# A change to a kernel

A Trainium2 kernel in raw Bass. Each change is traced through the code before it is run; then its result is given, and at the end why.

## The inputs

From the reference program:

~~~python
D_MODEL = 1024
BATCH = 1
SEQ = 512
DEPTH = 1
HEAD_DIM = 64
RWKV_HEADS = 16
RWKV_DIM = RWKV_HEADS * HEAD_DIM
DECAY_LORA = 64
AAA_LORA = 64
GATE_LORA = 160
GN_EPS = HEAD_DIM * 1e-5
RWKV_IN = 3 * RWKV_DIM + DECAY_LORA + AAA_LORA + GATE_LORA
DIL_GROUPS = ((128, 1), (512, 4), (2048, 16))
HEADS_PER_GROUP = 4
ATTN_HEADS = 3 * HEADS_PER_GROUP
ATTN_DIM = ATTN_HEADS * HEAD_DIM
ATTN_OUT_DIM = HEADS_PER_GROUP * HEAD_DIM
IN_SPLITS = (RWKV_DIM, RWKV_DIM, RWKV_DIM, DECAY_LORA, AAA_LORA, GATE_LORA,
             ATTN_DIM, ATTN_DIM, ATTN_DIM, D_MODEL, D_MODEL)
N_IN = RWKV_IN + 3 * ATTN_DIM + 2 * D_MODEL
MEM_LEN = 256
XATTN_HEADS = 4
XATTN_HEAD_DIM = D_MODEL // XATTN_HEADS
FFN_DIM = 4 * D_MODEL
NORM_EPS = 1e-6
DEPTH_2 = 2
F_WIDTH = D_MODEL
F_GROUP_DIM = 128
F_GROUPS = F_WIDTH // F_GROUP_DIM
RET_HEADS = 4
RET_DK = D_MODEL // RET_HEADS
RET_DV = D_MODEL // RET_HEADS
RET_QK = RET_HEADS * RET_DK
RET_V = RET_HEADS * RET_DV
CHUNK = 128
N_MOD = 6
def setup_inputs(seed=0):
    out = dict(first_inputs(seed))
    for name, value in second_inputs(seed + 1).items():
        if name != "x":
            out[name + "_2"] = value
    return out
def setup_inputs(seed=0):
    import zlib
    import numpy as np
    out = dict(_drawn_inputs(seed))
    spreads = {}
    factors = {'norm_mix_g': 3.945,
     'w2': 3.452,
     'a0': 4.133,
     'k_k': 5.35,
     'k_a': 3.173,
     'gn_w': 8.0,
     'gn_b': 8.0,
     'norm_x_g': 8.0,
     'norm_mem_g': 8.0,
     'norm_ffn_g': 3.089,
     'norm1_g_2': 7.319,
     'norm2_g_2': 6.045,
     'conv_b_2': 6.457,
     'final_g_2': 2.843}
    for name, (base, spread) in spreads.items():
        noise = np.random.default_rng([zlib.crc32(name.encode()), seed]).standard_normal(out[name].shape)
        drawn = base * np.exp(spread * noise) if base else spread * noise
        out[name] = __import__('jax').numpy.asarray(drawn.astype(out[name].dtype))
    for name, factor in factors.items():
        out[name] = (out[name] * factor).astype(out[name].dtype)
    return out
~~~

## The kernel

This version passes the check below. Parts that the changes do not touch are left out, as marked.

~~~python
import itertools
from contextlib import ExitStack
import numpy as np
import concourse.bass as bass
from concourse import mybir
P = 128
F32 = mybir.dt.float32
F32R = mybir.dt.float32r
ALU = mybir.AluOpType
ACT = mybir.ActivationFunctionType
AX_X = mybir.AxisListType.X
D = 1024
S = 512
M = 256
KT = D // P
TC = S // P
CH = 64
NC = S // CH
PAIRS = 8
# ... lines 20 to 26 left out
TAIL, W2 = 4, S // 2
BANKS = 4
ARENA = 20128
UNIT = 1024
ADA = 48
# ... lines 32 to 52 left out
HALF_WAVES = S // 2 + 1
EVEN = HALF_WAVES + 1
WAVES = P + 2
# ... lines 56 to 61 left out
class Plan:
    def __init__(self):
        self.tiles, self.stages, self.source, self.conv, self.splits, self.gates = [], {}, [], [], {}, {}
# ... lines 65 to 91 left out
        for which, j in order:
# ... lines 93 to 101 left out
        def add(at, key, weight, col, src, order=range(KT)):
# ... lines 103 to 145 left out
    def split(self, name, buf, n, free_after, but=0):
        self.splits[name] = (len(self.conv), len(self.conv) + n)
        for j in range(n):
            self.conv.append((buf, j, self.stages[free_after][1] - but if free_after else 0, slice(0, S)))
    def split_halves(self, name, buf, free_after):
        self.splits[name] = (len(self.conv), len(self.conv) + 2 * KT)
        for h in range(2):
            for j in range(KT):
                self.conv.append((buf, j, self.stages[free_after][1] if h else 0, slice(W2 * h, W2 * (h + 1))))
# ... lines 155 to 187 left out
    before = "x_out"
# ... lines 189 to 192 left out
        before = f"down{c}"
# ... lines 194 to 207 left out
        before = f"ret_out{l}"
# ... lines 209 to 215 left out
def build_program(nc, plan, ap, out):
    tiles, stages, conv, splits = plan.tiles, plan.stages, plan.conv, plan.splits
# ... lines 218 to 220 left out
        for i, (u, _, _) in enumerate(T["blocks"]):
# ... lines 222 to 231 left out
    with ctx:
# ... lines 233 to 235 left out
        def sem(name):
            if name not in sems:
                sems[name] = ctx.enter_context(nc.semaphore(name))
            return sems[name]
# ... lines 240 to 244 left out
        acts = {"A2": sb("act2", [P, 2, KT, S], F32R), "A1": sb("act1", [P, 2, KT, S], F32R)}
# ... lines 246 to 250 left out
        tmp = sb("tmp", [P, 2, S])
        with nc.sbuf_tensor("squares_r", [P, TC, 256], F32R) as squares_r:
            pass
        squares = sb("squares", [P, 2, S])
        square_sum = sb("square_sum", [P, S])
# ... lines 256 to 262 left out
        banks = [psum[:, i, :] for i in range(8)]
        free_at = [0]
        def take(*shape):
            n = 1
            for x in shape:
                n *= x
            a = arena[:, free_at[0]:free_at[0] + n]
            free_at[0] += n
            assert free_at[0] <= ARENA, (free_at[0], ARENA)
            if len(shape) == 2:
                return a.rearrange("p (a b) -> p a b", b=shape[1])
            if len(shape) == 3:
                return a.rearrange("p (a b c) -> p a b c", b=shape[1], c=shape[2])
            return a
# ... lines 277 to 344 left out
        XPT_HI, XPT_LO = acts["YA"][:, 0], acts["YA"][:, 1]
# ... lines 346 to 349 left out
        ADA_W = take(4, UNIT)
        ADA_SUM = take(2, UNIT)
# ... lines 352 to 355 left out
        waves_at = [0]
        def waves(n, rows=P):
            waves_at[0] += n
# ... lines 359 to 370 stand in the diff
        W_SUMS = take(2, UNIT)
        NYQUIST_AT = free_at[0]
        take(EVEN)
# ... lines 374 to 382 stand in the diff
        free_at[0] = base
        COS = reset
        SIN = take(S)
# ... lines 386 to 400 left out
        RQ_HI, RK_HI = acts["YA"][:, 0], acts["YA"][:, 1]
        RV_HI = squares_r[:, :, :]
        RP_HI = acts["A2"][:, :, KT - 2:KT, :]
# ... lines 404 to 414 left out
        both_gains = small[:, 2 * ADA + 72:2 * ADA + 80]
        spare = small[:, 4 * ADA - 1:4 * ADA]
        half_k_a, rest_k_a = small[:, 0:KT], small[:, KT:2 * KT]
        def shifts_of(l, i):
            return mods[:, ADA * l + 24 * i:ADA * l + 24 * i + KT]
# ... lines 420 to 433 left out
        NOW = list(range(stages["qk1"][0], stages["v1"][1])), list(range(stages["lora"][0], stages["rkv0"][1]))
# ... lines 435 to 522 left out
        def beside(p):
            if p + 2 < PAIRS:
                return list(range(*stages[f"rkv{p + 2}"]))
            t = stages["gate_a"][0] + 4 * (p + 2 - PAIRS)
            return list(range(t, t + 4))
        NORMS = ["mix", "mem", "x", "ffn", "final", "n2_0", "n1_1", "n2_1", "out"]
        CLOSED = {"final": f"down{len(chunks_of(FF1)) - 1}"}
        for l in range(LAYERS):
            CLOSED[f"n2_{l}"] = f"out{l}"
            CLOSED["out" if l == LAYERS - 1 else f"n1_{l + 1}"] = f"ff_out{l}_{len(chunks_of(FF2)) - 1}"
# ... lines 533 to 540 left out
        def half_cols(h):
            return slice(W2 * h, W2 * (h + 1))
# ... lines 543 to 546 left out
        def split_source(q, cols):
            if conv[q][3] == slice(0, S):
                return tmp[:, q % 2, cols]
            return normalised_half(q)
        def raw_free(eng, u):
            if u in SUM_UNITS:
                eng.wait_ge(sem("w_summed"), SUM_UNITS.index(u) + 1)
            else:
                low_made(eng, u)
# ... lines 556 to 562 stand in the diff
        def half_requests(name):
            t = stages[CLOSED[name]][1] - 1
            n = TC if name == "final" else TC // 2
# ... lines 566 to 571 left out
        for p in range(PAIRS):
            last = stages[f"rkv{p + 1}"][1] - 1 if p + 1 < PAIRS else stages["gate_a"][0] + 3
            REQUESTS += [(last, 2 * TC)] * (p > 0) + [(last, 2 * TC, 3)] * (p + 1 < PAIRS)
        REQUESTS += [(stages["gate_a"][1] - 1, 2 * TC)]
        REQUESTS += [(stages["mix_out"][0] + 4, M // P), (stages["mem_k"][0] + 4, TC), (stages["up0"][0] + 2, TC, 2)]
        REQUESTS += half_requests("final")
        for l in range(LAYERS):
            if l:
                REQUESTS += half_requests(f"n1_{l}")
# ... lines 581 to 586 left out
        LAST_INVERSE = tmp[:, 0, half_cols(0)]
# ... lines 588 to 623 left out
        def _(pool):
            done = [0]
            def low_weights(end):
                for u in range(done[0], min(end, n_units)):
# ... lines 628 to 633 left out
                    for c in range(0, UNIT, UNIT // 4):
# ... lines 635 to 637 left out
                        ins = nc.gpsimd.tensor_tensor(w_lo[:, k, cols], weights_of(u)[:, cols], w_hi[:, k, cols].bitcast(F32),
# ... lines 639 to 661 left out
        def _(pe):
            seen = {"low": 0, "weights": 0, "folded": 0, "spectrum": 0}
            def tile(t, first_conv, n=S, only=None, half=None, norm=None, scaled=True, inside=None):
                T = tiles[t]
                if T["previous"] is not None and not only and half != 1:
                    evacuated(pe, T["previous"])
                if norm and half == 1 and not only:
                    pe.wait_ge(sem("half_taken"), half_tile(norm, t - stages[CLOSED[norm]][0]) + 1)
# ... lines 670 to 673 left out
                for i, (u, col, k) in enumerate(T["blocks"]):
# ... lines 675 to 688 left out
                    first, last = i == 0, i == len(T["blocks"]) - 1
# ... lines 690 to 731 left out
            def fourier_tile(i):
# ... lines 733 to 754 left out
                nc.tensor.matmul(even[:, 0:EVEN], NYQUIST_W[:, P * j:P * (j + 1)], NYQUIST, start=False, stop=True).then_inc(
                    sem("tile_done"), 1)
            requests = [0]
            def sum_last(name, n=S):
# ... lines 759 to 762 left out
                for c in range(n // P):
                    cols = slice(c * P, (c + 1) * P)
                    nc.tensor.matmul(banks[5][:, c:c + 1], square_sum[:, cols], ones[:, 0:1], start=(c == 0), stop=False,
                                     skip_group_check=True)
# ... lines 767 to 855 left out
            def spread_residual():
# ... lines 857 to 860 left out
                mm.then_inc(sem("residual_spread"), 1)
# ... lines 862 to 1333 left out
            for c, _ in enumerate(chunks_of(FF1)):
                for name, split in ((f"up{c}", "n_ffn"), (f"down{c}", f"hidden{c}")):
# ... lines 1336 to 1350 left out
                    if name == CLOSED["final"]:
                        closing(name, split, "final", opened, conditioning)
# ... lines 1353 to 1356 left out
            for l in range(LAYERS):
                t0 = stages[f"fourier_in{l}"][0]
                def fourier_features(p):
# ... lines 1360 to 1367 left out
                    for o, rows in ((banks[4][:, 0:WAVES], slice(0, P)), (banks[4][:, WAVES:2 * WAVES], slice(P, 2 * P)),
                                    (banks[4][0:1, 2 * WAVES:3 * WAVES], slice(2 * P, 2 * P + 1))):
                        nc.tensor.matmul(o, x[:, rows], COS_FEATURE, start=True, stop=False)
                        nc.tensor.matmul(o, X_MIDDLE[0:KT, rows], MIDDLE_FEATURE[p], start=False, stop=True)
                    for b in range(2):
# ... lines 1373 to 1382 stand in the diff
                    if n == 0:
                        pe.wait_ge(sem("residual_copied"), 1)
# ... lines 1385 to 1397 stand in the diff
                for j in (3, 4):
                    gate_tile(f"fourier_out{l}", f"n1_{l}", j)
                folded_tile(l, "middle")
# ... lines 1401 to 1405 left out
                gate_tile(f"fourier_out{l}", f"n1_{l}", 5)
# ... lines 1407 to 1415 left out
                gate_tile(f"fourier_out{l}", f"n1_{l}", 6, range(KT // 2))
                fourier_features(3)
                gate_tile(f"fourier_out{l}", f"n1_{l}", 6, range(KT // 2, KT))
                fourier_tokens(3)
                fourier_nyquist()
                gated_stage(f"fourier_out{l}", f"n1_{l}", None)
                def head_tiles(hd, what):
                    for t in range(*stages[f"ret_{what}{l}_{hd}"]):
                        tile(t, splits[f"n1_{l}"][0])
# ... lines 1425 to 1490 left out
        def _(act):
            ahead = [0]
            counts = {}
            def done(ins, signal, wait=False):
                counts[signal] = counts.get(signal, 0) + 1
                ins.then_inc(sem(signal), 1)
                if wait:
                    act.wait_ge(sem(signal), counts[signal])
            def follow(t):
                T = tiles[t]
                again = T["rows"] and tiles[t + 1]["blocks"][0][0] == T["blocks"][0][0]
                last = min(max(u for u, _, _ in T["blocks"]) + (0 if again else 3), n_units - 1)
                if t == len(tiles) - 1:
                    last = n_units - 1
                cast_to(last)
            def cast_to(last):
                while ahead[0] <= last:
# ... lines 1508 to 1516 left out
                    nc.scalar.copy(w_hi[:, k, :], weights_of(u)).then_inc(sem("w_high"), 1)
                    ahead[0] += 1
            def take_tile(t, dst, n=S, func=ACT.Copy, scale=1.0, b0=0):
                if t not in NOW[0] and t not in NOW[1] and not tiles[t]["rows"]:
                    follow(t)
                tile_done(act, t)
                nc.scalar.activation(dst, banks[bank_of(t)][:, 0:n], func, scale=scale).then_inc(
                    sem(f"bank_free{bank_of(t)}"), 1)
            def take_high(t, dst, n=S, scale=1.0):
                if not tiles[t]["rows"]:
                    follow(t)
                tile_done(act, t)
                nc.scalar.activation(dst, banks[bank_of(t)][:, 0:n], ACT.Copy, scale=scale).then_inc(sem("xa_high"), 1)
            def high(q, shift=None, src=None):
# ... lines 1531 to 1538 left out
                ins.then_inc(sem("high_done"), 1)
# ... lines 1540 to 1555 left out
            def scaled_square(j, s, cols):
                if s >= 2:
                    act.wait_ge(sem("scaled_sq_used"), s - 1)
                nc.scalar.activation(scaled_squares[:, s % 2, cols], H[:, j, cols], ACT.Square,
                                     scale=prm("g_final", j)).then_inc(sem("scaled_sq_ready"), 1)
            def square_half(name, j, h):
# ... lines 1562 to 1569 left out
                if name == "final":
                    scaled_square(j, s - squares_before(name), half_cols(h))
            def closing(name, following=None):
                t0 = stages[CLOSED[name]][0]
                for j in range(FULL):
# ... lines 1575 to 1577 left out
                    if name == "final":
                        scaled_square(j, j, slice(0, S))
                follow(t0 + FULL)
                for j in range(FULL, KT):
                    square_half(name, j, 0)
                    cast_to(tiles[t0 + KT - 1]["blocks"][-1][0])
                    if following:
                        cast_opening(following, spare_slots(name))
# ... lines 1586 to 1598 stand in the diff
                cast_opening(following, 5)
            for i, (a, b) in enumerate(X_PARTS[0:2]):
                act.dma_start(H[:, a:b, :], ap["x"][:, a:b, :]).then_inc(sem(f"ld_x{i}"), 16)
            act.wait_ge(sem("warm_ready"), 1)
            done(nc.scalar.activation(squares[:, 1, 0:8], tmp[:, 0, 0:8], ACT.Identity), "table_loaded", wait=True)
            act.wait_ge(sem("ld_gain"), 16)
            for j in range(KT):
# ... lines 1606 to 1608 left out
                done(nc.scalar.activation(acts["A2"][:, 0, j, :], H[:, j, :], ACT.Identity, scale=prm("g_mix", j)), "x_high")
                if j == 1:
                    act.wait_ge(sem("w_landed0"), 16)
                    nc.scalar.copy(w_hi[:, 0, UNIT // 2:UNIT], w_raw[:, 0, UNIT // 2:UNIT]).then_inc(sem("w_high"), 1)
# ... lines 1613 to 1625 left out
            def take_operand(t):
# ... lines 1627 to 1630 left out
                else:
                    take_tile(t, QK[:, 6 * half + j, :], scale=0.125 if j < 3 else 1.0)
# ... lines 1633 to 1640 left out
            def take_slot(it, part):
                for t in slot_tiles(it, part):
                    first = KT * (NOW[0] + NOW[1]).index(t)
                    if t < stages["lora"][0]:
                        if tiles[t]["rows"]:
# ... lines 1646 to 1687 left out
            def half_tanh(name, p, dst, bias):
                side_made(act, name, p)
                nc.scalar.activation(dst, banks[7][:], ACT.Tanh, bias=half_bias[:, bias + p:bias + p + 1],
                                     scale=0.5).then_inc(sem("side_emptied"), 1)
# ... lines 1692 to 1722 left out
            done(nc.scalar.copy(HEADS_R, heads), "heads_rounded", wait=True)
            high_products(0)
            for p in range(PAIRS):
# ... lines 1726 to 1744 left out
                def next_rates():
# ... lines 1746 to 1748 left out
                    nc.scalar.activation(A_, z[:, 1, :], ACT.Tanh, bias=half_bias[:, 9 + p:10 + p],
                                         scale=0.5).then_inc(sem("rw_emptied_a"), 1)
# ... lines 1751 to 1787 left out
                if p:
                    side_made(act, "zg", p - 1)
                    nc.scalar.copy(GATE, banks[7][:]).then_inc(sem("side_emptied"), 1)
# ... lines 1791 to 1861 left out
            def take_memory(t):
                T = tiles[t]
# ... lines 1864 to 1882 left out
            for hd in range(XH):
# ... lines 1884 to 1894 left out
                for m in range(2):
                    done(nc.scalar.copy(XPT_HI[:, m, :], banks[6 + m][:]), "x_turned")
# ... lines 1897 to 1902 left out
            done(nc.scalar.activation(c_act, prm("c", 0, ADA_CHUNKS), ACT.Silu), "c_ready")
            for j in range(KT):
# ... lines 1905 to 1908 left out
                nc.scalar.activation(acts["A1"][:, 0, j, :], H[:, j, :], ACT.Identity, scale=prm("g_ffn", j)).then_inc(
                    sem("high_done"), 1)
                square("ffn", j, H[:, j, :])
            cast_opening("up0", 5)
            for c, _ in enumerate(chunks_of(FF1)):
                q = splits[f"hidden{c}"][0]
                t0, t1 = stages[f"up{c}"]
                for t in range(t0, t1):
# ... lines 1917 to 1920 left out
                    nc.scalar.activation(tmp[:, (q + t - t0) % 2, :], RELU[:, i % 2, :], ACT.Square).then_inc(
                        sem("tmp_ready"), 1)
                    high(q + t - t0)
                if CLOSED["final"] == f"down{c}":
                    closing("final", "fourier_in0")
                else:
                    for t in range(*stages[f"down{c}"]):
                        follow(t)
            for l in range(LAYERS):
# ... lines 1930 to 1945 stand in the diff
                    take_tile(plan.gates[f"fourier_out{l}"][0][j], MERGED[:, j, :], func=ACT.Sigmoid)
                def take_folded(what):
                    t = plan.folded[l][what]
# ... lines 1949 to 1951 left out
                    if what == "middle":
                        ins = nc.scalar.copy(X_MIDDLE[0:KT, 0:HALF_WAVES], b[0:KT, 0:HALF_WAVES])
                    else:
# ... lines 1955 to 1957 left out
                        if what[0] == "even":
                            ins = nc.scalar.copy(XC[:, p % 2, 0:HALF_WAVES], b[:, 0:HALF_WAVES])
                        else:
                            ins = nc.scalar.copy(XS[:, p % 2, 1:S // 2], b[:, 1:S // 2])
                    ins.then_inc(sem(f"bank_free{bank_of(t)}"), 1)
                def take_features(p):
                    n = KT // 2 * l + p
                    act.wait_ge(sem("f_feat"), n + 1)
                    if n >= 2:
                        act.wait_ge(sem("f_made"), n - 1)
                    x = banks[4][:, 0:2 * WAVES].rearrange("p (b f) -> p b f", f=WAVES)
                    y = banks[4][0:1, 2 * WAVES:3 * WAVES]
# ... lines 1970 to 1982 stand in the diff
                take_folded(("even", 1))
                take_features(0)
                take_folded(("odd", 1))
                take_gate(5)
# ... lines 1987 to 1996 left out
                take_gate(6)
                high_spectrum(3)
                act.wait_ge(sem("f_nyquist"), l + 1)
                for i in (0, 2):
                    done(nc.scalar.copy(NYQUIST[32 * i:32 * i + KT, 0:HALF_WAVES], banks[4][0:KT, 0:HALF_WAVES]), "f_rows_high")
                for j in range(KT):
                    follow(FOURIER_TILES[KT * l + j])
                    tile_done(act, FOURIER_TILES[KT * l + j])
                    done(nc.scalar.copy(UF[:, j % 2, 1:S // 2], banks[5 + j % 2][:, 1:S // 2]), "odd_copied")
                    if j == 3:
                        take_gate(7)
                def take_values(hd):
# ... lines 2009 to 2011 left out
                    last = tiles[t0]["blocks"][-1][0]
                    for t in range(t0, t0 + TC):
                        c = t - t0
                        cast_to(last + (0, 1, 1, 2)[c])
                        tile_done(act, t)
                        for i, values in enumerate((RV, RV_NEXT)):
                            src, shift = banks[bank_of(t)][:, 256 * i:256 * (i + 1)], ret_shift[:, TC * i + c:TC * i + c + 1]
# ... lines 2019 to 2114 left out
            nc.scalar.copy(LAST_INVERSE, banks[6][:, half_cols(0)]).then_inc(sem("inverse_copied"), 1)
# ... lines 2116 to 2119 left out
        def _(dve):
            counts = {}
            V_ = nc.vector
            def do(ins, signal="vector_step", value=None):
                if value is None:
                    value = counts[signal] = counts.get(signal, 0) + 1
                ins.then_inc(sem(signal), 1)
                dve.wait_ge(sem(signal), value)
# ... lines 2128 to 2138 left out
            def low(q, shift=None, src=None):
# ... lines 2140 to 2142 left out
                dve.wait_ge(sem("high_done"), q + 1)
# ... lines 2144 to 2217 left out
            def add_half(name, j, h, scale):
# ... lines 2219 to 2224 left out
                ins = (V_.tensor_tensor(x, x, y, ALU.add) if scale is None else
                       V_.scalar_tensor_tensor(x, y, scale, x, ALU.mult, ALU.add))
                do(ins, *((f"bank_free{bank_of(t)}", tiles[t]["use"]) if h else ("half_taken", half_tile(name, j) + 1)))
            def closing(name, scale, behind=lambda j: None):
                t0 = stages[CLOSED[name]][0]
                for j in range(FULL + 1):
                    if j:
                        add_squares(name, j - 1)
                        if name == "final":
                            add_scaled(j - 1, slice(0, S))
                    if j < FULL:
                        add_to_h(t0 + j, j, scale(j))
                    else:
                        add_half(name, FULL, 0, scale(FULL))
                    behind(j)
                for j in range(FULL + 1, KT):
                    add_half(name, j, 0, scale(j))
                    add_half_squares(name, j - 1, 0)
                    behind(j)
                add_half_squares(name, KT - 1, 0)
                half_statistic(name, 0)
                add_half(name, FULL, 1, scale(FULL))
                spread_of(name)
            def last_half(name, i, scale):
                for j in range(FULL + 1, KT):
                    if i == late_at(name)[j - FULL - 1]:
                        add_half_squares(name, j - 1, 1)
                        add_half(name, j, 1, scale(j))
                if i == stat_at(name):
                    half_statistic(name, 1)
                if i == KT:
# ... lines 2256 to 2262 stand in the diff
                    for i in range(at[0], end):
                        low(q0 + i, None if shifts is None else shifts[:, i % KT:i % KT + 1])
                    at[0] = max(at[0], end)
                for i in range(2 * KT):
                    last_half(name, i, scale)
                    if i in LATE_AT:
                        lows(i)
# ... lines 2270 to 2278 stand in the diff
                statistic(banks[5][:, 0:n // P], D, n // P, EPS)
                beside()
                spread_out()
            def scaled_by(dst, src, g, signal, n=S):
                do(V_.scalar_tensor_tensor(dst, src, g, banks[4][:, 0:n], ALU.mult, ALU.mult), signal)
            def add_to_h(t, j, scale=None):
                if scale is None:
                    take_tile(t, lambda b: V_.tensor_tensor(H[:, j, :], H[:, j, :], b[:], ALU.add))
                else:
                    take_tile(t, lambda b: V_.scalar_tensor_tensor(H[:, j, :], b[:], scale, H[:, j, :], ALU.mult,
                                                                   ALU.add))
            do(V_.memset(tmp[:, 0, :], 0.0), "warm_ready")
            dve.wait_ge(sem("w_landed0"), 16)
            do(V_.tensor_copy(w_hi[:, 0, 0:UNIT // 2], w_raw[:, 0, 0:UNIT // 2]), "first_high")
            dve.wait_ge(sem("ld_gain"), 16)
            for j in range(KT):
                dve.wait_ge(sem("x_high"), j + 1)
                do(V_.scalar_tensor_tensor(acts["A2"][:, 1, j, :], H[:, j, :], prm("g_mix", j),
                                           acts["A2"][:, 0, j, :].bitcast(F32), ALU.mult, ALU.subtract), "x_low")
# ... lines 2298 to 2300 left out
            def normalised(j, d):
                scaled_by(d, H[:, j, :], prm("g_mix", j), "tmp_ready")
                if j == 1:
                    do(V_.tensor_copy(square_sum[:], banks[4][:]))
# ... lines 2305 to 2307 left out
            def query_or_key(scale):
                i = taken[0]
                taken[0] += 1
                take_tile(stages["qk0"][0] + i, lambda b: V_.scalar_tensor_tensor(
                    QK[:, i, :], b[:], scale, square_sum[:], ALU.mult, ALU.mult))
# ... lines 2313 to 2327 left out
            def shift(t, i, mu, dst):
# ... lines 2329 to 2334 left out
            def shifts(p, which):
# ... lines 2336 to 2496 left out
            for p in range(PAIRS):
# ... lines 2498 to 2518 left out
                def scanned(c):
                    last = c == NC - 2
# ... lines 2521 to 2720 left out
            def weighted_low(j):
                dve.wait_ge(sem("high_done"), splits["n_ffn"][0] + j + 1)
# ... lines 2723 to 2751 left out
            for c, _ in enumerate(chunks_of(FF1)):
# ... lines 2753 to 2759 left out
                def behind(j):
                    modulate(16 * c + 8 + j)
                    l = 16 * c + 8 + j - (ADA_SPAN + ADA_LATE + 2)
                    if 0 <= l < LAYERS:
                        dve.wait_ge(sem("ada_summed"), ADA_BLOCKS)
                        do(V_.tensor_tensor(mods[:, ADA * l:ADA * (l + 1)], banks[6][:, ADA * l:ADA * (l + 1)],
                                            prm(f"ada_b{l}", 0, ADA), ALU.add))
                        for i in range(2):
                            do(V_.scalar_tensor_tensor(scaled[:, 16 * l + 8 * i:16 * l + 8 * i + 8],
                                                       mods[:, ADA * l + 24 * i + 8:ADA * l + 24 * i + 16], 1.0,
                                                       prm(f"norm{i + 1}_{l}", 0, 8), ALU.add, ALU.mult))
                    if l == LAYERS:
                        do(V_.tensor_tensor(both_gains, scaled[:, 0:KT], prm("g_final", 0, KT), ALU.mult))
                if CLOSED["final"] == f"down{c}":
                    closing("final", lambda j: None, behind)
                else:
                    for j in range(KT):
                        add_to_h(stages[f"down{c}"][0] + j, j)
                        behind(j)
            for l in range(LAYERS):
                def mod(which, j):
                    return mods[:, ADA * l + 8 * which + j:ADA * l + 8 * which + j + 1]
# ... lines 2782 to 2798 stand in the diff
                                        ALU.subtract), "nf_low")
                def sums_free(i):
                    if i >= 2:
                        low_made(dve, SUM_UNITS[i - 2])
                def input_sums(p):
                    i = (KT + KT // 2) * l + p
                    u = SUM_UNITS[i]
                    for v in (u, u + 1):
                        dve.wait_ge(sem(f"w_landed{v % RAWS}"), 16 * (v // RAWS + 1))
                    sums_free(i)
                    x, y = w_raw[:, u % RAWS, :], w_raw[:, (u + 1) % RAWS, :]
                    do(V_.tensor_tensor(W_SUMS[:, i % 2, :], x, y, ALU.add))
                    do(V_.tensor_tensor(y, x, y, ALU.subtract), "w_summed")
                def output_sums(j):
                    i = (KT + KT // 2) * l + KT // 2 + j
                    u = SUM_UNITS[i]
                    dve.wait_ge(sem(f"w_landed{u % RAWS}"), 16 * (u // RAWS + 1))
                    sums_free(i)
# ... lines 2817 to 2836 stand in the diff
                    do(V_.tensor_tensor(spectrum[:, 1, p, :], banks[6 + p % 2][:], spectrum[:, 0, p, :].bitcast(F32),
                                        ALU.subtract), "f_low")
                def residual(j):
                    if l == 0:
                        dve.wait_ge(sem("residual_copied"), 1)
                        do(V_.scalar_tensor_tensor(H[:, j, :], H[:, j, :], prm("g_final", j), square_sum[:], ALU.mult,
                                                   ALU.mult))
                do(V_.memset(NYQUIST.bitcast(F32), 0.0), "f_zeroed")
                do(V_.memset(UF[:, :, 0:1], 0.0))
                do(V_.memset(UF[:, :, S // 2:HALF_WAVES], 0.0))
                input_sums(1)
# ... lines 2848 to 2857 stand in the diff
                low_spectrum(0)
                residual(4)
                residual(5)
# ... lines 2861 to 2869 left out
                do(V_.tensor_tensor(NYQUIST[32:32 + KT, 0:HALF_WAVES], banks[4][0:KT, 0:HALF_WAVES],
                                    NYQUIST[0:KT, 0:HALF_WAVES].bitcast(F32), ALU.subtract), "f_rows")
                ahead = {0: (3,), 2: (4,), 3: (5,), 4: (6, 7)}
                for j in range(KT):
# ... lines 2874 to 2878 left out
                    do(V_.tensor_tensor(JOINED[:, 0:HALF_WAVES], even[:, 0:HALF_WAVES], odd[:, 0:HALF_WAVES], ALU.add))
                    do(V_.tensor_tensor(JOINED[:, HALF_WAVES:S], even[:, 255:0:-1], odd[:, 255:0:-1], ALU.subtract),
# ... lines 2881 to 2883 left out
                def rotate(hd, what, dst):
# ... lines 2885 to 2889 left out
                    do(V_.tensor_tensor(dst[:, 0, :], ROT[:, 0, :], ROT[:, 1, :], ALU.subtract))
# ... lines 2891 to 2978 left out
def constant_arrays():
# ... lines 2980 to 2992 left out
    for l in range(1, 6):
        b = 2 ** l
        levels.append((pos[:, None] // (2 * b) == s[None, :] // (2 * b)) & (pos[:, None] % (2 * b) >= b)
# ... lines 2996 to 2998 left out
    tables["reset"] = np.broadcast_to(np.arange(S) % CH != 0, (P, S))
    tables["quads"] = i[:, None] // ADA_ROWS == np.arange(ADA_GROUPS)[None, :]
    table = np.concatenate([np.asarray(tables[n], f) for n, _ in TABLE], 1)
    far = 1e30
    steps = i[:, None] + P - np.arange(2 * P)[None, :]
    dist = [np.where((steps >= 0) & (steps <= P), steps, far)]
    steps = i[:, None] + 3 * P - np.arange(4 * P)[None, :]
    for dilation in (4, 16):
        dist.append(np.where((steps >= 0) & (steps % dilation == 0), steps, far))
    dist = np.concatenate(dist, 1).astype(f)
    def sequence_waves(t, s):
        a = 2 * np.pi * (np.outer(t, s) % S) / S
        return [np.cos(a) / np.sqrt(S), -np.sin(a) / np.sqrt(S)]
# ... lines 3012 to 3017 left out
    a = 2 * np.pi * (np.outer(np.arange(CH + 1), np.arange(CH + 1)) % P) / P
    dft = [beside_each_other(np.cos(a[0:CH]) / np.sqrt(P), WAVES), beside_each_other(np.sin(a[0:CH]) / np.sqrt(P), P)]
    for p in range(KT // 2):
        middle = np.zeros((P, WAVES))
        for g in range(2):
            middle[2 * p + g, CH * g:CH * (g + 1)] = np.cos(a[CH, 0:CH]) / np.sqrt(P)
# ... lines 3024 to 3031 stand in the diff
    strips = []
    d = np.arange(896)[None, :] - 384 - i[:, None]
    for h in range(XH):
        fwd, bwd = np.log1p(-2.0 ** (-5.0 - h)), np.log1p(-2.0 ** (-5.5 - h))
        strips.append(np.exp(np.where(d >= 0, fwd * d, -bwd * d)) / 16)
    return dict(table=table, dist=dist, dft=np.concatenate(dft, 1).astype(f), rotary=rotary,
# ... lines 3038 to 3044 left out
def lay_out(inputs, plan):
# ... lines 3046 to 3048 left out
    thrice = np.concatenate([np.arange(3360), np.arange(3328, 3360), np.arange(3328, 3360)])
    names["w_in_lora"] = pad_to(w_in[:, :, thrice[3072:]], 384)
    order = np.concatenate([np.arange(P) + 1024 * s + P * p for p in range(PAIRS) for s in range(3)])
    names["w_in_pair"] = w_in[:, :, order]
    group = [np.arange(P) + P * (2 * g + half) for half in range(2) for g in range(3)]
# ... lines 3054 to 3056 left out
    first = np.concatenate([P * g + np.arange(CH) for g in range(KT)])
    second = np.concatenate([P * g + np.append(CH, P - np.arange(1, CH)) for g in range(KT)])
    names["w_fourier_2"] = x["w_fourier_2"][:, np.concatenate([first, second]), :]
    names["w_fourier_2"][:, KT * CH + CH * np.arange(KT), :] = 0
    nyquist = np.zeros((LAYERS, P, UNIT), x["w_fourier_2"].dtype)
    for i in range(3):
        nyquist[:, 32 * i:32 * i + KT, :] = x["w_fourier_2"][:, P * np.arange(KT) + CH, :]
# ... lines 3064 to 3121 left out
~~~

## The check

Each version is built for the chip and then run in the instruction-level simulator with its race detector on. The run must end, and the outputs must be finite and agree with the reference within bounds. A version can fail by a data race, a semaphore race, a deadlock, NaN or inf, wrong values, a read of memory that it has not written, or a refusal by the build. The simulator fills memory that was never written with NaN and refuses most reads of bytes that still belong to an earlier tile.

## Change 1, to the kernel above

~~~diff
--- before.py
+++ after.py
@@ -359,12 +359,12 @@
             return DFT[0:rows, waves_at[0] - n:waves_at[0]]
         COS_FEATURE, SIN_FEATURE = waves(WAVES), waves(P)
         MIDDLE_FEATURE = [waves(WAVES, KT) for _ in range(KT // 2)]
-        COS_TOKEN, SIN_TOKEN = [waves(HALF_WAVES) for _ in range(2)], [waves(S // 2 - 1) for _ in range(2)]
-        LAST_TOKEN = waves(HALF_WAVES, 1)
+        COS_TOKEN = [waves(HALF_WAVES) for _ in range(2)]
+        LAST_AND_SIN, SIN_TOKEN = waves(S), waves(S // 2 - 1)
+        LAST_TOKEN = LAST_AND_SIN[0:1, 0:HALF_WAVES]
         XC, XS = take(2, EVEN), take(2, S // 2)
         X_MIDDLE = take(EVEN)
         PF = squares[:].rearrange("p a (i f) -> p a i f", f=P)
-        PF_LAST = take(2, P)
         PF_TOP = take(2, KT)
         PF_TOP_LAST = take(KT)
         TWICE = take(KT)
@@ -374,9 +374,8 @@
         NYQUIST = arena_r[:, NYQUIST_AT:NYQUIST_AT + EVEN]
         NYQUIST_W = acts["YA"][:, 0].rearrange("p a s -> p (a s)")
         SPECTRUM_AT = free_at[0]
-        FIRST_HALF = take(KT, W2)
-        nyquist_raw = take(UNIT)
-        take(2 * (KT // 2) * S - KT * W2 - UNIT)
+        FIRST_HALF, SECOND_HALF = take(KT, W2 + 1), take(KT, W2 + 1)
+        nyquist_raw = W_SUMS[:, 1, :]
         spectrum = arena_r[:, SPECTRUM_AT:SPECTRUM_AT + KT * S].rearrange("p (q a s) -> p q a s", a=KT // 2, s=S)
         UF = gate_buf
         JOINED = tmp[:, 0, :]
@@ -556,7 +555,9 @@
         def normalised_half(q):
             for l in range(LAYERS):
                 if 0 <= q - splits[f"n1_{l}"][0] < KT:
-                    return FIRST_HALF[:, q - splits[f"n1_{l}"][0], :]
+                    return FIRST_HALF[:, q - splits[f"n1_{l}"][0], 0:W2]
+                if 0 <= q - splits[f"n1_{l}"][1] + KT < KT:
+                    return SECOND_HALF[:, q - splits[f"n1_{l}"][1] + KT, 0:W2]
             return banks[5 + q % 2][:, 0:W2]
         def half_bank(h):
             return banks[7 if h else 4]
@@ -1373,10 +1374,6 @@
                         mm = nc.tensor.matmul(banks[5][:, P * b:P * (b + 1)], y[:, P * b:P * (b + 1)], SIN_FEATURE, start=True,
                                               stop=True)
                     mm.then_inc(sem("f_feat"), 1)
-                def cosines(o, first, second, last):
-                    nc.tensor.matmul(o, first, COS_TOKEN[0], start=True, stop=False)
-                    nc.tensor.matmul(o, second, COS_TOKEN[1], start=False, stop=False)
-                    return nc.tensor.matmul(o, last, LAST_TOKEN, start=False, stop=True)
                 def fourier_tokens(p):
                     n = KT // 2 * l + p
                     pe.wait_ge(sem("f_features"), n + 1)
@@ -1385,13 +1382,16 @@
                     if n >= 2:
                         pe.wait_ge(sem("f_low"), n - 1)
                     b, x = banks[6 + p % 2], PF[:, p % 2, :, :]
-                    cosines(b[:, 0:HALF_WAVES], x[:, 0, :], x[:, 1, :], PF_LAST[0:1, p % 2, :])
-                    for i in range(2):
-                        mm = nc.tensor.matmul(b[:, HALF_WAVES:S], x[:, 2 + i, :], SIN_TOKEN[i], start=i == 0, stop=i == 1)
-                    mm.then_inc(sem("f_made"), 1)
+                    nc.tensor.matmul(b, x[:, 2, :], LAST_AND_SIN, start=True, stop=False)
+                    nc.tensor.matmul(b[:, 0:HALF_WAVES], x[:, 0, :], COS_TOKEN[0], start=False, stop=False)
+                    nc.tensor.matmul(b[:, 0:HALF_WAVES], x[:, 1, :], COS_TOKEN[1], start=False, stop=True)
+                    nc.tensor.matmul(b[:, HALF_WAVES:S], x[:, 3, :], SIN_TOKEN, start=False, stop=True).then_inc(
+                        sem("f_made"), 1)
                 def fourier_nyquist():
-                    cosines(banks[4][0:KT, 0:HALF_WAVES], PF_TOP[:, 0, :], PF_TOP[:, 1, :], PF_TOP_LAST[0:1, :]).then_inc(
-                        sem("f_nyquist"), 1)
+                    o = banks[4][0:KT, 0:HALF_WAVES]
+                    nc.tensor.matmul(o, PF_TOP[:, 0, :], COS_TOKEN[0], start=True, stop=False)
+                    nc.tensor.matmul(o, PF_TOP[:, 1, :], COS_TOKEN[1], start=False, stop=False)
+                    nc.tensor.matmul(o, PF_TOP_LAST[0:1, :], LAST_TOKEN, start=False, stop=True).then_inc(sem("f_nyquist"), 1)
                 opening_halves(f"fourier_in{l}", f"n1_{l}", f"n1_{l}" if l else "final")
                 if l == 0:
                     spread_residual()
@@ -1586,13 +1586,12 @@
                 square_half(name, FULL, 1)
                 if following:
                     cast_opening(following, 2)
-            def high_halves(split, norm, following, shifts=None, beside=lambda i: None):
+            def high_halves(split, norm, following, shifts=None):
                 for i, q in enumerate(range(*splits[split])):
                     for j in range(FULL + 1, KT):
                         if i == LATE_AT[j - FULL - 1]:
                             square_half(norm, j, 1)
                     high(q, None if shifts is None else shifts[:, i % KT:i % KT + 1])
-                    beside(i)
                     for n in range(3, 6):
                         if i == CAST_AT[n - 3]:
                             cast_opening(following, n)
@@ -1930,16 +1929,10 @@
                 act.dma_start(DFT, ap["dft"]).then_inc(sem("fourier_tables"), 16)
                 act.wait_ge(sem("low_done"), splits[f"n1_{l}"][0])
                 act.dma_start(nyquist_raw, ap["nyquist_w"][l]).then_inc(sem("ld_nyquist"), 16)
-                def folded_high(i):
-                    if i > KT:
-                        j = i - KT - 1
-                        act.wait_ge(sem("nf_ready"), KT * l + j + 1)
-                        nc.scalar.copy(acts["A2"][:, 0, j, :], tmp[:, j % 2, :]).then_inc(sem("nf_high"), 1)
-                high_halves(f"n1_{l}", f"n1_{l}" if l else "final", f"fourier_in{l}", shifts_of(l, 0), folded_high)
-                folded_high(2 * KT)
-                if l == 0:
-                    act.wait_ge(sem("residual_spread"), 1)
-                    nc.scalar.copy(square_sum[:], banks[7][:]).then_inc(sem("residual_copied"), 1)
+                high_halves(f"n1_{l}", f"n1_{l}" if l else "final", f"fourier_in{l}", shifts_of(l, 0))
+                def folded_high(j):
+                    act.wait_ge(sem("nf_ready"), KT * l + j + 1)
+                    nc.scalar.copy(acts["A2"][:, 0, j, :], tmp[:, j % 2, :]).then_inc(sem("nf_high"), 1)
                 act.wait_ge(sem("ld_nyquist"), 16 * (l + 1))
                 done(nc.scalar.copy(NYQUIST_W, nyquist_raw), "f_rows_rounded")
                 def take_gate(j):
@@ -1970,13 +1963,24 @@
                     nc.scalar.copy(PF[:, p % 2, 0:2, :], x[:, :, 0:P])
                     nc.scalar.copy(PF[:, p % 2, 2:4, :], banks[5][:, 0:2 * P].rearrange("p (b f) -> p b f", f=P))
                     nc.scalar.copy(PF_TOP[:, :, 2 * p:2 * p + 2], x[:, :, P:WAVES])
-                    nc.scalar.copy(PF_LAST[0:1, p % 2, :], y[:, 0:P])
+                    nc.scalar.copy(PF[0:1, p % 2, 2, :], y[:, 0:P])
                     nc.scalar.copy(PF_TOP_LAST[0:1, 2 * p:2 * p + 2], y[:, P:WAVES]).then_inc(sem("f_features"), 1)
                 def high_spectrum(p):
                     act.wait_ge(sem("f_made"), KT // 2 * l + p + 1)
                     nc.scalar.copy(spectrum[:, 0, p, :], banks[6 + p % 2][:]).then_inc(sem("f_high"), 1)
-                for j in range(5):
+                for j in range(3):
                     take_gate(j)
+                for j in range(2):
+                    folded_high(j)
+                take_gate(3)
+                for j in range(2, 5):
+                    folded_high(j)
+                take_gate(4)
+                for j in range(5, KT):
+                    folded_high(j)
+                if l == 0:
+                    act.wait_ge(sem("residual_spread"), 1)
+                    nc.scalar.copy(square_sum[:], banks[7][:]).then_inc(sem("residual_copied"), 1)
                 take_folded("middle")
                 take_folded(("even", 0))
                 take_folded(("odd", 0))
@@ -2256,7 +2260,7 @@
                     spread_of(name)
             def half_inverse(h):
                 return half_bank(h)[:, 0:W2]
-            def split_halves(split, name, scale, gain, shifts=None, beside=lambda i: None, behind=lambda i: None):
+            def split_halves(split, name, scale, gain, shifts=None):
                 q0, q1 = splits[split]
                 at = [0]
                 def lows(end):
@@ -2270,9 +2274,7 @@
                     h, j = divmod(i, KT)
                     do(V_.scalar_tensor_tensor(normalised_half(q0 + i), H[:, j, half_cols(h)], gain(j),
                                                half_inverse(h), ALU.mult, ALU.mult), "tmp_ready")
-                    beside(i)
                     lows(i)
-                    behind(i)
                 lows(2 * KT)
             def inverse_deviation(name, n=S, beside=lambda: None):
                 dve.wait_ge(sem("sq_used"), squares_before(name) + KT)
@@ -2782,17 +2784,12 @@
                 def gain(i):
                     return lambda j: scaled[:, 16 * l + 8 * i + j:16 * l + 8 * i + j + 1]
                 do(V_.tensor_scalar(TWICE, shifts_of(l, 0), 2.0, None, ALU.mult))
-                def fold(i):
-                    if i < KT:
-                        return
-                    dve.wait_ge(sem("high_done"), splits[f"n1_{l}"][0] + i + 1)
-                    j, shift = i - KT, shifts_of(l, 0)[:, i - KT:i - KT + 1]
-                    x, y, o = FIRST_HALF[:, j, :], normalised_half(splits[f"n1_{l}"][0] + i), tmp[:, j % 2, :]
-                    mirrored = y[:, W2 - 1:0:-1]
-                    do(V_.scalar_tensor_tensor(o[:, 1:W2], x[:, 1:W2], TWICE[:, j:j + 1], mirrored, ALU.add, ALU.add))
-                    do(V_.tensor_tensor(o[:, HALF_WAVES:S], x[:, 1:W2], mirrored, ALU.subtract))
-                    do(V_.tensor_scalar(o[:, 0:1], x[:, 0:1], shift, None, ALU.add))
-                    do(V_.tensor_scalar(o[:, W2:HALF_WAVES], y[:, 0:1], shift, None, ALU.add), "nf_ready")
+                for x in (FIRST_HALF, SECOND_HALF):
+                    do(V_.tensor_scalar(x[:, :, W2], shifts_of(l, 0), -1.0, None, ALU.mult))
+                def fold(j):
+                    x, y, o = FIRST_HALF[:, j, :], SECOND_HALF[:, j, ::-1], tmp[:, j % 2, :]
+                    do(V_.scalar_tensor_tensor(o[:, 0:HALF_WAVES], x, TWICE[:, j:j + 1], y, ALU.add, ALU.add))
+                    do(V_.tensor_tensor(o[:, HALF_WAVES:S], x[:, 1:W2], y[:, 1:W2], ALU.subtract), "nf_ready")
                 def folded_low(j):
                     dve.wait_ge(sem("nf_high"), KT * l + j + 1)
                     do(V_.tensor_tensor(acts["A2"][:, 1, j, :], tmp[:, j % 2, :], acts["A2"][:, 0, j, :].bitcast(F32),
@@ -2817,20 +2814,23 @@
                     raw, h = w_raw[:, u % RAWS, :], UNIT // 2
                     do(V_.tensor_tensor(W_SUMS[:, i % 2, 0:h], raw[:, 0:h], raw[:, h:UNIT], ALU.add))
                     do(V_.tensor_tensor(W_SUMS[:, i % 2, h:UNIT], raw[:, 0:h], raw[:, h:UNIT], ALU.subtract), "w_summed")
-                def behind(i):
-                    if i > KT + 1:
-                        folded_low(i - KT - 2)
-                    if i == KT + 3:
-                        input_sums(0)
                 if l:
                     split_halves(f"n1_{l}", f"n1_{l}", lambda j: mods[:, ADA * (l - 1) + 40 + j:ADA * (l - 1) + 41 + j],
-                                 gain(0), shifts_of(l, 0), lambda i: fold(i - 1), behind)
+                                 gain(0), shifts_of(l, 0))
                 else:
-                    split_halves("n1_0", "final", lambda j: None, lambda j: both_gains[:, j:j + 1], shifts_of(0, 0),
-                                 lambda i: fold(i - 1), behind)
+                    split_halves("n1_0", "final", lambda j: None, lambda j: both_gains[:, j:j + 1], shifts_of(0, 0))
                 do(V_.memset(XS[:, :, 0:1], 0.0))
-                fold(2 * KT - 1)
-                folded_low(KT - 2)
+                rows = slice(64, 96)
+                for j in range(KT):
+                    fold(j)
+                    if j:
+                        folded_low(j - 1)
+                    if j == 1:
+                        input_sums(0)
+                    if j == 3:
+                        dve.wait_ge(sem("f_rows_rounded"), l + 1)
+                        do(V_.tensor_tensor(NYQUIST_W[rows, :], nyquist_raw[rows, :], NYQUIST_W[rows, :].bitcast(F32),
+                                            ALU.subtract), "f_rows_low")
                 folded_low(KT - 1)
                 def low_spectrum(p):
                     dve.wait_ge(sem("f_high"), KT // 2 * l + p + 1)
@@ -2848,10 +2848,6 @@
                 residual(0)
                 residual(1)
                 input_sums(2)
-                rows = slice(64, 96)
-                dve.wait_ge(sem("f_rows_rounded"), l + 1)
-                do(V_.tensor_tensor(NYQUIST_W[rows, :], nyquist_raw[rows, :], NYQUIST_W[rows, :].bitcast(F32), ALU.subtract),
-                   "f_rows_low")
                 residual(2)
                 residual(3)
                 input_sums(3)
@@ -3024,8 +3020,8 @@
             middle[2 * p + g, P + g] = np.cos(a[CH, CH]) / np.sqrt(P)
         dft.append(middle)
     dft += [sequence_waves(i + P * c, np.arange(HALF_WAVES))[0] for c in range(2)]
+    dft.append(np.where(i[:, None] == 0, sequence_waves(np.array([S // 2]), np.arange(HALF_WAVES))[0], 0.0))
     dft += [sequence_waves(i + P * c, np.arange(1, S // 2))[1] for c in range(2)]
-    dft.append(np.broadcast_to(sequence_waves(np.array([S // 2]), np.arange(HALF_WAVES))[0], (P, HALF_WAVES)))
     inv_freq = (f(10000.0) ** (-i.astype(f) / f(P))).astype(f)
     angle = (inv_freq[:, None] * np.arange(S, dtype=f)[None, :]).astype(f).astype(np.float64)
     rotary = np.stack([np.cos(angle), np.sin(angle)], 1).astype(f)
~~~

### Trace

1. Hunks in order.
 - Tables: `LAST_AND_SIN` (512) and one `SIN_TOKEN` replace two sine slices and the old last slice; `PF_LAST` goes.
 - Arena: `SECOND_HALF` appears, both halves are 257 wide, and `nyquist_raw` becomes `W_SUMS[:, 1, :]`.
 - `normalised_half`: the second half moves from banks 5/6 to SBUF.
 - PE: `cosines` is inlined; the token group opens over the whole of bank 6 or 7.
 - ACT: `high_halves` loses `beside`; `folded_high`, the residual copy and the gates are reordered; the last feature goes to `PF[0:1, p % 2, 2, :]`.
 - DVE: `split_halves` loses its hooks; a constant column is written; `fold` is rewritten; one loop holds folds, `input_sums(0)` and `f_rows_low`.
 - Host: the order of the `dft` pieces changes.

2. Table widths. Before: 2·257 + 2·255 + 257 = 1281. After: 2·257 + 512 + 255 = 1281. The host emits cos0, cos1, last (257), sin0 (255), sin1 (255), so `LAST_AND_SIN` covers last plus sin0 and `SIN_TOKEN` is sin1. The `np.where` broadcasts (128,1) with (1,257). `LAST_TOKEN` is row 0 of the first 257 columns. Widths and order agree.

3. Does placing the last feature in row 0 of the first sine block spoil the sine sum? For token 0, `-np.sin(a)` is zero in all of columns 1..255, so row 0 contributes nothing to columns 257..511. In columns 0..256 the new table is zero except in row 0, so the sine features of tokens 1..127 contribute zero, being finite. Row 0 gives exactly last × wave. The algebra holds.

4. PSUM group. `nc.tensor.matmul(b, x[:, 2, :], LAST_AND_SIN, start=True, stop=False)` clears the bank and writes all 512 columns. The two cosine matmuls add into 0:257, the second sine adds into 257:512, and each part ends with `stop=True`. The Trainium skill's PSUM page says a matmul without the first flag adds where the bit is set, and the first one set every column. Output is 512 fp32, one bank. `f_made` rides on the last matmul, and matmuls complete in order.

5. ACT writes `PF[:, p % 2, 2:4, :]`, then `PF_TOP`, then overwrites `PF[0:1, p % 2, 2, :]` with no wait between. Is that write-after-write ordered? The ScalarE queue is strict FIFO by the skill, with one other instruction between. Strict FIFO alone is not a data-visibility statement; the DVE page measures stale same-engine reads, not reordered writes. The surrounding code lets PE read all five copies on the increment of the last, `f_features`, so it relies on completion in order on ACT. Under that same order the row-0 copy is the later writer. Yet the `table_loaded` copy is issued with `wait=True`, and whether the detector wants such a wait here is not printed. This stays the residual risk.

6. Arena space. `PF_LAST` returns 256 words. The tail was 4096 and is now 2·8·257 = 4112. The net is 240 words fewer, and `spectrum` (4096) still fits inside its region.

7. Are the halves dead when `spectrum` overwrites them? `high_spectrum` waits for `f_made`, which follows feature matmuls on folded tiles, whose operand A2 comes from every `nf_high` and `nf_low`. All folds are past by then. The exact PE wait in the folded tile is left out.

8. `nyquist_raw` in `W_SUMS` slot 1. The DMA is issued after `low_done` reaches the split's start. `input_sums(0)` has i = 12l, slot 0; `input_sums(1)` has slot 1 and comes after the loop. Readers of the raw rows are the ACT copy (`f_rows_rounded`) and the DVE subtract at j == 3, which waits for that copy; `do` waits for its own end. So the overwrite follows both reads. For l = 1, slot 1 was last filled by `output_sums(7)`, i = 11. Its Pool and ACT readers feed PE tiles of layer 0, and later retention and FFN results must pass PE before the lows that the wait counts. Those tiles follow that unit, so a chain exists.

9. Fold arithmetic. `y` is the reversed 257-wide row: y[0] = SECOND[256] = −s, y[t] = x[512−t], y[256] = x[256]. FIRST[256] = −s. Then o[0] = x0 + 2s − s, o[t] = x[t] + 2s + x[512−t], o[256] = −s + 2s + x[256]: the old results. The odd part has 255 columns, 257..511, as before. The constant column is written as [P, 8] with `do` before the splits, and the splits write only 0:W2, so it survives and was written before its read. A reversed access already stands in `even[:, 255:0:-1]`.

10. `normalised_half`: q in [s1−8, s1−1] gives index 0..7 of SECOND, and the first eight give FIRST. No bank needs recycling now, so dropped hooks take away no needed wait here.

11. `tmp` reuse. fold(0) fills slot 0, fold(1) slot 1, then `folded_low(0)` waits for `nf_high` 1. fold(2) rewrites slot 0 after both readers. In general fold(j+1) follows `folded_low(j-1)`. Last: fold(7), `folded_low(6)`, `folded_low(7)`. The two slots are protected.

12. Deadlock: ACT takes gates 0–2 before `folded_high(0)`, and `follow` casts up to three units ahead. Could a cast wait for `w_summed` 1, which comes only after `folded_low(0)`? `high_halves` already casts openings 3..5 before any gate. If each gate holds one unit and the folded middle is next, gate 2 casts to index 5 and gate 3 is the first to need index 6. Before gate 3 ACT emits `folded_high` 0 and 1, and `input_sums(0)` needs only `folded_low(0)`. Gate 4 needs no later sum. The take of "middle" reaches further, and all `folded_high` precede it, so `input_sums(1)` is reachable. The plan's unit order is left out, but the reordered issue fits it.

13. `f_rows_rounded` is emitted before any gate, so the j == 3 wait cannot circle. The operands of that subtract all start at partition 64.

14. Residual: bank 7 is now held until after gate 4 and the folds. Gates use `bank_of`, and `BANKS` is 4; features use 4 and 5. PE waits `residual_copied` at n == 0 before writing tokens, and the DVE residual waits for it too. ACT reaches the copy without needing either.

15. Weighing. No printed line yields a certain fault. The riskiest new access is the row-0 overwrite in `PF`, closed by ScalarE's FIFO order and by `f_features` on the final copy; next is the cast-ahead around gate 3. The forecast is that the version passes, with a detector complaint over the overwrite as the main alternative.

Verdict before the run: it passes the check (chance of passing: 69 in 100).

### Result

The version failed with a data race.

~~~text
RaceCondition: Single-core race (core 0)
WRITE(squares) without proper synchronization with prior op WRITE(squares) which is Activation instruction #793, but this WRITE is only synchronized with Activation instructions through #789.
Prior Instruction I-24665 : ACT TensorCopy out=[dt.float32@squares_set+256:[[1024, 128], [1, 256]]] in=[dt.float32@bank_set+2560:[[4096, 128], [1, 256]]] 
Current Instruction I-24667 : ACT TensorCopy out=[dt.float32@squares_set+256:[[1024, 1], [1, 128]]] in=[dt.float32@bank_set+2308:[[4096, 1], [1, 128]]] 
~~~

## Why change 1 failed

Another version passed the same check. Against the failing version:

~~~diff
--- before.py
+++ after.py
@@ -1382,10 +1382,10 @@
                     if n >= 2:
                         pe.wait_ge(sem("f_low"), n - 1)
                     b, x = banks[6 + p % 2], PF[:, p % 2, :, :]
-                    nc.tensor.matmul(b, x[:, 2, :], LAST_AND_SIN, start=True, stop=False)
-                    nc.tensor.matmul(b[:, 0:HALF_WAVES], x[:, 0, :], COS_TOKEN[0], start=False, stop=False)
-                    nc.tensor.matmul(b[:, 0:HALF_WAVES], x[:, 1, :], COS_TOKEN[1], start=False, stop=True)
-                    nc.tensor.matmul(b[:, HALF_WAVES:S], x[:, 3, :], SIN_TOKEN, start=False, stop=True).then_inc(
+                    nc.tensor.matmul(b[:, 0:HALF_WAVES], x[:, 0, :], COS_TOKEN[0], start=True, stop=False, skip_group_check=True)
+                    nc.tensor.matmul(b[:, HALF_WAVES:S], x[:, 3, :], SIN_TOKEN, start=False, stop=False, skip_group_check=True)
+                    nc.tensor.matmul(b[:, 0:HALF_WAVES], x[:, 1, :], COS_TOKEN[1], start=False, stop=False, skip_group_check=True)
+                    nc.tensor.matmul(b, x[:, 2, :], LAST_AND_SIN, start=False, stop=True, skip_group_check=True).then_inc(
                         sem("f_made"), 1)
                 def fourier_nyquist():
                     o = banks[4][0:KT, 0:HALF_WAVES]
@@ -1960,8 +1960,9 @@
                         act.wait_ge(sem("f_made"), n - 1)
                     x = banks[4][:, 0:2 * WAVES].rearrange("p (b f) -> p b f", f=WAVES)
                     y = banks[4][0:1, 2 * WAVES:3 * WAVES]
+                    done(nc.scalar.copy(PF[:, p % 2, 2:4, :], banks[5][:, 0:2 * P].rearrange("p (b f) -> p b f", f=P)), "f_sines")
                     nc.scalar.copy(PF[:, p % 2, 0:2, :], x[:, :, 0:P])
-                    nc.scalar.copy(PF[:, p % 2, 2:4, :], banks[5][:, 0:2 * P].rearrange("p (b f) -> p b f", f=P))
+                    act.wait_ge(sem("f_sines"), n + 1)
                     nc.scalar.copy(PF_TOP[:, :, 2 * p:2 * p + 2], x[:, :, P:WAVES])
                     nc.scalar.copy(PF[0:1, p % 2, 2, :], y[:, 0:P])
                     nc.scalar.copy(PF_TOP_LAST[0:1, 2 * p:2 * p + 2], y[:, P:WAVES]).then_inc(sem("f_features"), 1)
~~~

The message names two ACT copies into `squares`, the buffer behind `PF`. I-24665 reads offset 2560 = 5·512, which is bank 5, so it is `nc.scalar.copy(PF[:, p % 2, 2:4, :], ...)`. I-24667 reads 2308 = 4·512 + 260, and 260 is `2 * WAVES`, so it is `nc.scalar.copy(PF[0:1, p % 2, 2, :], y[:, 0:P])`. Both write from offset 256, which makes `p % 2` zero. On partition 0 the second rewrites 128 of the 256 elements that the first wrote.

Before the change the last feature went to `PF_LAST`, a buffer of its own, so the copies did not overlap. Now the result depends on their order. Between them stands only the `PF_TOP` copy, with no wait. The prior write is Activation instruction #793, while the current one is synchronized only through #789. The deciding rule comes from the message: for the race detector, issue order on ACT does not order two overlapping writes.

The repair issues the bank 5 copy first with `done(..., "f_sines")` and puts `act.wait_ge(sem("f_sines"), n + 1)` before the row-0 copy. That orders the writes by completion, a cure rather than a silencing. Its other hunk reorders the PE's token matmuls and adds `skip_group_check=True`; the message names no PE instruction, so that hunk does not bear on this fault, and the run does not show whether the grouping in step 4 would have passed.

The Trainium skill calls ScalarE's queue strict FIFO and measures stale same-engine reads on a chip, but states nothing about overlapping ScalarE writes, so harm on a chip is unclear (not run).

The trace in hindsight. Step 5 found the very pair and left it as "the residual risk"; step 15 then called it "closed by ScalarE's FIFO order and by `f_features` on the final copy". Neither closes it. FIFO gives issue order. `f_features` is waited on by PE after all five copies, so it orders PE's reads and holds back no ACT instruction.

The step is right that the code lets PE read all five copies on the last increment and so relies on their completing in order. Its error is to carry that over to the overwrite: the copies were disjoint before the change, and the detector still asks for a wait on ACT between two overlapping writes.

The printed code showed the missing piece: `done` offers `wait=True`, which adds `act.wait_ge(sem(signal), counts[signal])`, and the DVE's `do` waits after every instruction. The printed ACT code asks for such a wait at `"table_loaded"` and at `"heads_rounded"`; the new overwrite has none.

Step 5 also calls the `table_loaded` instruction a copy; it is an `activation` with `ACT.Identity`. The sums in steps 2 and 6 recount correctly.

To carry over. When a change moves one ScalarE output into bytes that an earlier ScalarE instruction writes, look for a semaphore wait on ACT between the two writes; queue order, or an increment that only another engine waits on, does not order them for the checker.
